# A change to a kernel

A Trainium2 kernel in Tile. Each change is traced through the code before it is run; then its result is given, and at the end why.

## The inputs

From the reference program:

~~~python
D_MODEL = 1024
BATCH = 1
SEQ = 256
DEPTH = 1
GLA_HEADS = 4
GLA_DK = D_MODEL // 8
GLA_DV = D_MODEL // 4
GLA_GATE_RANK = 16
GLA_GATE_TAU = 16.0
GLA_CHUNK = 64
GDN_HEADS = 8
GDN_DK = D_MODEL // 8
GDN_DV = D_MODEL // 8
GDN_CONV = 5
GDN_CHUNK = 64
N_GROUPS = 4
EXPERTS_PER_GROUP = 8
N_EXPERTS = N_GROUPS * EXPERTS_PER_GROUP
TOP_K = 2
D_EXPERT = D_MODEL // 4
MOE_BLOCK = 128
EPS = 1e-6
GLA_QK = GLA_HEADS * GLA_DK
GLA_V = GLA_HEADS * GLA_DV
GDN_QK = GDN_HEADS * GDN_DK
GDN_V = GDN_HEADS * GDN_DV
IN_SPLITS = (
    GLA_QK, GLA_QK, GLA_V, GLA_V,
    GLA_GATE_RANK, GLA_GATE_RANK,
    GDN_QK, GDN_QK, GDN_V, GDN_V,
    4 * GDN_HEADS,
    D_MODEL, D_MODEL,
)
D_IN = sum(IN_SPLITS)
DEPTH_2 = 2
RET_HEADS = 4
RET_HEAD_DIM = D_MODEL // 2 // RET_HEADS
RET_VALUE_DIM = D_MODEL // 2 // RET_HEADS
RET_CHUNK = 128
RET_WIDTH = RET_HEADS * RET_VALUE_DIM
WIN_Q_HEADS = 8
WIN_KV_HEADS = 2
WIN_HEAD_DIM = D_MODEL // 2 // WIN_Q_HEADS
WINDOW = 128
LN_EPS = 1e-5
def setup_inputs(seed=0):
    out = dict(first_inputs(seed))
    for name, value in second_inputs(seed + 1).items():
        if name != "x":
            out[name + "_2"] = value
    return out
def setup_inputs(seed=0):
    import zlib
    import numpy as np
    out = dict(_drawn_inputs(seed))
    spreads = {}
    factors = {'gdn_norm_w': 3.006,
     'ret_gn_gain_2': 23.306,
     'sink_logit_2': 34.142,
     'router_coarse_b_2': 26.691,
     'router_fine_b_2': 7.804}
    for name, (base, spread) in spreads.items():
        noise = np.random.default_rng([zlib.crc32(name.encode()), seed]).standard_normal(out[name].shape)
        drawn = base * np.exp(spread * noise) if base else spread * noise
        out[name] = jnp.asarray(drawn.astype(out[name].dtype))
    for name, factor in factors.items():
        out[name] = (out[name] * factor).astype(out[name].dtype)
    return out
~~~

## The kernel

This version passes the check below. Parts that the changes do not touch are left out, as marked.

~~~python
import math
from contextlib import ExitStack
import numpy as np
import concourse.bass as bass
import concourse.tile as tile
from concourse import mybir
from concourse._compat import with_exitstack
F32 = mybir.dt.float32
F32R = mybir.dt.float32r
I32 = mybir.dt.int32
AF = mybir.ActivationFunctionType
ALU = mybir.AluOpType
# ... lines 13 to 16 left out
D = 1024
KT = 8
EPS = 1e-6
LN_EPS = 1e-5
GN_EPS = 1e-6
NEG = -1e30
ALPHA = (2.0 * 2) ** 0.25
DIN = 9280
SLOTS = 64
NE = 32
WT0 = 6
WE = 14
WF = 10
LASTK = [[slice(0, 4), slice(4, KT)], [slice(0, 4), slice(4, 6), slice(6, KT)]]
LASTC = [slice(k * 256, (k + 1) * 256) for k in range(4)]
WL = (0,0,0,0,0)
WA = 5
# ... lines 34 to 40 stand in the diff
ORDER = "kkggqgqgvBgJvg"
C_GQ, C_GK, C_GV, C_GR = 0, 512, 1024, 2048
C_LR = 3072
C_DQ, C_DK, C_DV, C_DZ = 3104, 4128, 5152, 6176
C_DAB = 7200
C_MA, C_MB = 7232, 8256
def _pack(c):
    off, cols = {}, 0
    for k, v in c.items():
        off[k] = (cols, v.shape[1])
        cols += v.shape[1]
    return np.concatenate([np.asarray(v, np.float32) for v in c.values()], axis=1), off
def _constants():
    s = np.arange(P)[:, None]
    t = np.arange(P)[None, :]
    return _pack({"ident": s == t, "before": s < t, "ones": np.ones((P, P)),
# ... lines 57 to 87 left out
def _fourier_rows(w):
# ... lines 89 to 91 left out
    rows.append(np.concatenate([256 * g + k for g in range(4)]))
# ... lines 93 to 102 left out
class Kern:
    def __init__(self, ctx, tc, a, dbg=None):
# ... lines 105 to 112 left out
        self.chain = None
# ... lines 114 to 126 left out
    def rtile(self, dt=F32):
        pool = self.ring.pop(0)
        self.ring.append(pool)
# ... lines 130 to 132 left out
    def pj(self):
        return self.psA.tile([P, 2, 512], F32, name="pj", tag="pj")
    def pb(self):
        return self.psA.tile([P, 512], F32, name="pb", tag="pb")
    def ps(self, which=None):
        if which is None:
            which = self.pi = 1 - self.pi
        return self.psB.tile([P, 512], F32, name="ps", tag=f"ps{which}")
    def mm(self, *a, **k):
        ins = self.nc.tensor.matmul(*a, **k)
        return self.tc.keep_in_program_order(ins) if self.pin else ins
    def tr(self, out, src):
        ins = self.nc.tensor.transpose(out, src, self.ident)
        return self.tc.keep_in_program_order(ins) if self.pin else ins
    def split(self, pool, src, shape, tag, out=None, engine=None):
# ... lines 148 to 154 stand in the diff
            return f()
        with ExitStack() as es:
            es.enter_context(self.tc.high_priority())
            if engine in self.chain:
                es.enter_context(self.tc.issue_after(self.chain[engine]))
            ins = f()
        self.chain[engine] = ins.ins
        return ins
    def wsplit(self, wt, kt, n=512, out=None, engine=None):
        with self.tc.high_priority():
            return self.split(self.whl, wt[:, kt, 0:n], [P, n], "w", out, engine)
    def proj_tm(self, wt, hh, hl, n=512, order=range(KT), out=None, fill=None, ahead=()):
        ps = None
        if out is None:
            ps = self.pj()
            out = [ps[:, 0], ps[:, 1]]
        order = list(order)
        for i, kt in enumerate(order):
            wh, wl = ahead[i] if i < len(ahead) else self.wsplit(wt, kt, n)
            if fill is not None:
                fill(i)
            for tt in range(2):
                lh, ll = hh[:, kt, tt * P:(tt + 1) * P], hl[:, kt, tt * P:(tt + 1) * P]
                self.mm(out[tt][:, :n], lh, wh, start=i == 0, stop=False)
                self.mm(out[tt][:, :n], lh, wl, start=False, stop=False)
                self.mm(out[tt][:, :n], ll, wh, start=False, stop=i == KT - 1)
        return ps
    def proj_cm(self, wt, hh, hl, fill=None):
        ps = self.pj()
        for kt in range(KT):
            wh, wl = self.wsplit(wt, kt)
            if fill is not None:
                fill(kt)
            for i in range(4):
                o = ps[:, i // 2, (i % 2) * T:(i % 2 + 1) * T]
                cs = slice(i * P, (i + 1) * P)
                self.mm(o, wh[:, cs], hh[:, kt, :], start=kt == 0 and i % 2 == 0, stop=False, skip_group_check=True)
                self.mm(o, wh[:, cs], hl[:, kt, :], start=False, stop=False, skip_group_check=True)
                self.mm(o, wl[:, cs], hh[:, kt, :], start=False, stop=kt == KT - 1, skip_group_check=True)
        return ps
    def chunk(self, cm, wt, hh, hl, parts, rest, n=None):
        if self.chain is None:
            self.chain, self.todo = {}, []
        n = n or FILL[cm]
        def fill(q):
            for _ in range(min(n[q], len(self.todo))):
                self.todo.pop(0)()
        ps = (self.proj_cm if cm else self.proj_tm)(wt, hh, hl, fill=fill)
        self.todo += parts(ps) + [rest]
    def flush(self):
        while self.todo:
            self.todo.pop(0)()
    def load_w(self, w, c0, n=512, kp=False):
        t = self.rtile()
        v = t.rearrange("p (k c) -> p k c", k=KT)
        w = w.rearrange("(k p) c -> p k c", k=KT) if kp else w.rearrange("(p k) c -> p k c", k=KT)
        self.queue("sp", lambda: self.nc.sync.dma_start(v[:, :, :n], w[:, :, c0:c0 + n]))
        return v
    def transpose_split(self, src, hh, hl, cols, n=KT, scale=None):
        nc = self.nc
        for b in range(n // 2):
            ps = self.ps()
            pv = ps.rearrange("p (k t) -> p k t", k=2)
            for j in range(2):
                for tt in range(2):
                    nc.tensor.transpose(pv[:, j, tt * P:(tt + 1) * P], src[:, tt, cols(2 * b + j)], self.ident)
            if scale is None:
                ks = slice(2 * b, 2 * b + 2)
                last = nc.scalar.activation(hh[:, ks, :], pv, AF.Copy)
                nc.vector.tensor_tensor(hl[:, ks, :], pv, hh[:, ks, :].bitcast(F32), op=ALU.subtract)
                continue
            for j in range(2):
                kt = 2 * b + j
                last = nc.scalar.activation(hh[:, kt, :], pv[:, j, :], AF.Copy, scale=scale[:, kt:kt + 1])
                nc.vector.scalar_tensor_tensor(hl[:, kt, :], pv[:, j, :], scale[:, kt:kt + 1],
                                               hh[:, kt, :].bitcast(F32), op0=ALU.mult, op1=ALU.subtract)
        return last
    def rsqrt(self, out, ss, scale, eps, name):
# ... lines 233 to 238 left out
        for _ in range(3):
# ... lines 240 to 256 left out
    def mixer1(self):
# ... lines 258 to 261 left out
        m1 = outer.enter_context(tc.tile_pool(reuse_waits="tile", name="m1", bufs=1))
# ... lines 263 to 277 left out
        for o, src, n in ((0, C_LR, 16), (32, C_LR + 16, 16), (64, C_DAB, 32)):
            nc.sync.dma_start(ws[:, :, o:o + n], wv[:, :, src:src + n])
# ... lines 280 to 295 left out
        def bcast(dst, src, n):
            nc.gpsimd.dma_start(dst, bass.AP(tensor=src.tensor, offset=src.offset, ap=[[0, P], [1, n]]))
# ... lines 298 to 310 left out
        hh = m1.tile([P, KT, T], F32R, name="hh")
        hl = m1.tile([P, KT, T], F32R, name="hl")
# ... lines 313 to 320 left out
        for _ in range(WARM):
# ... lines 322 to 325 left out
        for tt in range(2):
            nc.scalar.activation(xn[:, tt, :], x[:, tt, :], AF.Square, accum_out=ss[:, tt:tt + 1])
            self.rsqrt(r[:, tt:tt + 1], ss[:, tt:tt + 1], 1.0 / D, EPS, f"n1{tt}")
            last = nc.vector.tensor_scalar(xn[:, tt, :], x[:, tt, :], r[:, tt:tt + 1], None, op0=ALU.mult)
        with tc.issue_after(last.ins):
            wsh, wsl = self.split(pe, ws, [P, KT, 96], "ws")
        self.first = self.transpose_split(xn, hh, hl, lambda kt: slice(kt, D, KT), scale=n1)
        pl = self.ps()
        for kt in range(KT):
            self.mm(pl[0:96, :T], wsh[:, kt, :], hh[:, kt, :], start=kt == 0, stop=False)
            self.mm(pl[0:96, :T], wsl[:, kt, :], hh[:, kt, :], start=False, stop=False)
            self.mm(pl[0:96, :T], wsh[:, kt, :], hl[:, kt, :], start=False, stop=kt == KT - 1)
        nc.vector.tensor_scalar(lrT, pl[0:64, :T], c1("onerow")[0:64, :], None, op0=ALU.add)
        dabT = pe.tile([P, T], F32, name="dabT")
        nc.scalar.activation(dabT[64:96, :], pl[64:96, :T], AF.Copy)
        pd = self.ps()
        for tt in range(2):
            nc.tensor.transpose(pd[:, tt * 32:tt * 32 + 32], dabT[64:96, tt * P:(tt + 1) * P],
                                self.ident[64:96, 64:96])
        nc.vector.tensor_copy(dab.rearrange("p t c -> p (t c)"), pd[:, 0:64])
        psc = self.ps()
        nc.tensor.transpose(psc[:, :120], cw, self.ident[:120, :120])
        nc.vector.tensor_copy(cwT, psc[:, :120])
        es.close()
        self.dump("dab", dab)
        dT = [self.big(f"dT{u}", [P, 2, 4, P]) if u < 2 else dp.tile([P, 2, 4, P], F32, name=f"dT{u}") for u in range(4)]
        self.gla(w_in, hh, hl, lrT, w2b, dab, alog, dtb, gnw, oa, dT)
        self.dump("oa", oa)
        gd = scr.enter_context(tc.tile_pool(reuse_waits="tile", name="gd", bufs=1, side="right"))
        gx = x.rearrange("p t (c w) -> p c t w", c=2)
        def gate(br, c, second, n=None):
            s = gx[:, c]
            wt = self.load_w(w_in, ((C_GR, C_DZ), (C_MA, C_MB))[second][br] + c * 512)
            th = self.cp.tile([P, 2, 512], F32, name="gth", tag="lngain") if second else s
            def parts(ps):
                def first():
                    self.queue("act", lambda: nc.scalar.activation(th, ps, AF.Tanh, scale=0.5))
                    if not second:
                        self.queue("dve", lambda: nc.vector.scalar_tensor_tensor(s, s, 1.0, ps, op0=ALU.add,
                                                                                 op1=ALU.mult))
                return [first]
            def rest():
                if not second:
                    if br == 1:
                        for tt in range(2):
                            sv = s[:, tt].rearrange("p (h d) -> p h d", h=4)
                            nc.gpsimd.tensor_tensor(sv, sv, gnw[:, None, 256:384].to_broadcast([P, 4, P]), op=ALU.mult)
                    return
                nc.vector.scalar_tensor_tensor(s, th, 1.0, s, op0=ALU.add, op1=ALU.mult)
                if br == 0:
                    cs = slice(c * 512, (c + 1) * 512)
                    nc.vector.tensor_tensor(oa[:, :, cs], oa[:, :, cs], s, op=ALU.mult)
            self.chunk(False, wt, hh, hl, parts, rest, n)
        gates = [(br, c, second) for br in range(2) for c in range(2) for second in range(2)]
        def more(n):
            for _ in range(n):
                gate(*gates.pop(0))
        self.gdn(gd, w_in, hh, hl, cwT, dT, ob, more)
        self.load_router(a["moe_w_group"][0], a["moe_w_router"][0], a["norm2_w"][0])
        cols = [("n2", a["norm2_w"][0], "(p k) -> p k", KT), ("nf", a["norm_f_w"], "(p k) -> p k", KT)]
        for l in range(2):
            for n in ("gain", "bias"):
                cols.append((f"1{l}" + n, a[f"ln1_{n}_2"][l], "(p k) -> p k", KT))
        for n in ("gain", "bias"):
            cols.append(("20" + n, a[f"ln2_{n}_2"][0], "(k p) -> p k", KT))
        cols.append(("gn", a["ret_gn_gain_2"][0], "(k p) -> p k", 4))
        for n, src, lay, k in cols:
            self.vec[n] = self.cp.tile([P, k], F32, name="v" + n)
            nc.gpsimd.dma_start(self.vec[n], src.rearrange(lay, k=k))
        self.vec["sink"] = self.cp.tile([P, 8], F32, name="vsink")
        bcast(self.vec["sink"], a["sink_logit_2"][0], 8)
        nc.gpsimd.tensor_scalar(self.vec["gn"], self.vec["gn"], 0.5, None, op0=ALU.mult)
# ... lines 398 to 402 left out
        def combine(c, tt):
            cs = slice(c * 512, (c + 1) * 512)
            for h in range(4 * c, 4 * c + 4):
                gs = slice(h * P, (h + 1) * P)
                self.queue("dve", lambda: nc.vector.scalar_tensor_tensor(
                    ob[:, tt, h, :], ob[:, tt, h, :], self.of[:, tt, h:h + 1], x[:, tt, gs], op0=ALU.mult, op1=ALU.mult))
            o = ob[:, tt, 4 * c:4 * c + 4].rearrange("p h d -> p (h d)")
            self.queue("dve", lambda: nc.vector.tensor_tensor(oa[:, tt, cs], oa[:, tt, cs], o, op=ALU.add))
        def turn(c):
            ps = self.pj().rearrange("p a (k t) -> p (a k) t", k=2)
            for k in range(4):
                for tt in range(2):
                    kt = 4 * c + k
                    self.tr(ps[:, k, tt * P:(tt + 1) * P], oa[:, tt, kt * P:(kt + 1) * P])
            def evacuate():
                ks = slice(4 * c, 4 * c + 4)
                self.queue("act", lambda: nc.scalar.activation(mh[c], ps, AF.Copy))
                self.queue("dve", lambda: nc.vector.tensor_tensor(ml[:, ks, :], ps, mh[c].bitcast(F32),
                                                                  op=ALU.subtract))
            return evacuate
        more(len(gates) - 1)
        ev = []
        self.todo += [lambda: combine(0, 0), lambda: combine(0, 1), lambda: ev.append(turn(0))]
        self.pin = True
        gate(*gates.pop(0), n=LASTF)
        (last, rest), self.todo = self.todo, []
        wts = [self.load_w(a["w_out"][0], c * 512, kp=True) for c in range(2)]
        po = self.pj()
        ps = [[po[:, 0], po[:, 1]], [self.ps(), self.ps()]]
        then = {(0, 0): lambda: ev.pop()(),
                (0, 1): lambda: (last(), rest(), combine(1, 0)),
                (1, 0): lambda: combine(1, 1),
                (1, 1): lambda: ev.append(turn(1)),
                (0, 2): lambda: ev.pop()()}
        class Mh:
            def __getitem__(self, k):
                return mh[k[1] // 4][k[0], k[1] % 4, k[2]]
        for c in range(2):
            for q in range(2):
                w = [self.wsplit(wts[c], 2 * q + j) for j in range(2)]
                then[c, q]()
                for tt in range(2):
                    self.out_products(ps[c][tt], Mh(), ml, w, q, tt, q == 0, False)
        ws = {}
        sh, sl = (m1.tile([P, 2, 2, 512], F32R, name="w" + t, tag=t) for t in ("hh", "hl"))
# ... lines 448 to 460 left out
        self.chain = None
# ... lines 462 to 467 left out
    def gla(self, w_in, hh, hl, lrT, w2b, dab, alog, dtb, gnw, oa, dT):
# ... lines 469 to 475 left out
        for d in range(2):
            l = g4.tile([P, 2, 512], F32, name=f"la{d}")
            s = g4.tile([P, 2, 512], F32, name=f"sp{d}")
            for tt in range(2):
# ... lines 480 to 483 left out
                nc.vector.scalar_tensor_tensor(s[:, tt, :], pz, 0.0, l[:, tt, :], op0=ALU.max, op1=ALU.subtract)
            la.append(l)
            sp.append(s)
# ... lines 487 to 496 left out
        for d in range(2):
            last = nc.scalar.activation(sp[d], sp[d], AF.Exp, scale=-1.0)
        nc.vector.tensor_scalar(w, u, 1.0, None, op0=ALU.add)
        with tc.issue_after(last.ins):
# ... lines 501 to 505 left out
        nc.vector.scalar_tensor_tensor(lg, z72[:, 64:72], 0.0, L72[:, 64:72], op0=ALU.min, op1=ALU.subtract)
# ... lines 507 to 511 left out
        nc.vector.scalar_tensor_tensor(lb, z[:, :, 16:32], 0.0, L[:, :, 16:32], op0=ALU.min, op1=ALU.subtract)
# ... lines 513 to 541 left out
        for d in range(2):
            nc.vector.tensor_tensor(la[d], la[d], sp[d], op=ALU.subtract)
# ... lines 544 to 547 left out
        for d in range(2):
# ... lines 549 to 562 left out
            ep.append(e1)
            en.append(e2)
            dec.append(dc)
# ... lines 566 to 575 left out
        ps = self.proj_cm(self.gq, hh, hl)
# ... lines 577 to 579 left out
        ps = self.proj_cm(self.load_w(w_in, C_GK), hh, hl)
# ... lines 581 to 584 left out
        for c in range(2):
            ps = self.proj_tm(self.load_w(w_in, C_GV + c * 512), hh, hl)
            nc.scalar.activation(v[:, :, c * 512:(c + 1) * 512], ps, AF.Copy)
        kk, psc = [], []
        for d in range(2):
# ... lines 590 to 597 left out
            psc.append(pS)
# ... lines 599 to 607 left out
            kk.append(la[d])
# ... lines 609 to 619 left out
        S = [{}, {}]
        prev = [None, None]
        for step in range(3):
            Sn = [g4.tile([P, 4, 256], F32, name=f"S{d}{step}", tag=f"S{d}{step}" if step else f"sp{d}")
                  for d in range(2)]
            for hp in range(2):
                pk = [self.ps(), self.ps()]
                for h in range(2):
                    hh_ = 2 * hp + h
                    for d in range(2):
                        c = step if d == 0 else 3 - step
# ... lines 631 to 634 left out
                for d in range(2):
                    c = step if d == 0 else 3 - step
                    if step == 0:
# ... lines 638 to 645 left out
            for d in range(2):
                c = step if d == 0 else 3 - step
# ... lines 648 to 651 left out
        for tt in range(2):
            for hp in range(2):
                po = self.ps()
                ops = []
                for h in range(2):
                    hh_ = 2 * hp + h
                    ops.append((slice(0, P), h, PT[:, tt * 4 + hh_, :], v[:, tt, hh_ * 256:(hh_ + 1) * 256]))
                    for d in range(2):
                        for hf in range(2):
                            c = 2 * tt + hf
                            if c in S[d]:
                                ops.append((slice(64 * hf, 64 * hf + 64), h, ep[d][:, hh_, c * 64:c * 64 + 64],
# ... lines 664 to 671 left out
                                         accum_out=ss[:, tt, hh_:hh_ + 1])
            self.rsqrt(rr[:, tt], ss[:, tt], 1.0 / 256, EPS, f"gla{tt}")
            for h in range(4):
                o = oa[:, tt, h * 256:(h + 1) * 256]
                nc.vector.scalar_tensor_tensor(o, o, rr[:, tt, h:h + 1], gnw[:, 0:256], op0=ALU.mult, op1=ALU.mult)
        es.close()
    def gdn(self, gd, w_in, hh, hl, cwT, dT, ob, more):
        nc, tc, sm, c1 = self.nc, self.tc, self.sm, self.c1
        ones = self.c("ones")
        qT = gd.tile([P, 8, T], F32, name="qT")
        kT = gd.tile([P, 8, T], F32, name="kT")
        ktok = gd.tile([P, 2, 8, P], F32, name="ktok")
        vtok = ob
        CT = gd.tile([P, 32, P], F32, name="CT")
        def conv(g, c, dst, rest):
# ... lines 687 to 694 stand in the diff
                            self.queue("act", lambda: nc.scalar.activation(dst[:, i, :], pv[:, i, :], AF.Copy, scale=wk))
                            continue
                        o = k - 2
                        t0, t1 = max(0, -o), min(T, T - o)
# ... lines 699 to 705 stand in the diff
            self.chunk(True, wt, hh, hl, parts, after)
        def inv_norm(src, name):
            sq = gd.tile([P, 4, T], F32, name="sq", tag="sq")
            nc.scalar.activation(sq, src, AF.Square)
            pss = self.ps()
            first = True
            for h in range(4):
                for tt in range(2):
                    self.mm(pss[:, tt * 4 + h:tt * 4 + h + 1], sq[:, h, tt * P:(tt + 1) * P], ones[:, 0:1],
                            start=first, stop=True, skip_group_check=True)
                    first = False
            r = sm.tile([P, 2, 4], F32, name=name)
            self.rsqrt(r.rearrange("p t h -> p (t h)"), pss[:, 0:8], 1.0, EPS, name)
            return r
        def bc4(ap):
# ... lines 721 to 750 left out
        def inverse():
# ... lines 752 to 765 left out
            for j in range(31, 0, -1):
# ... lines 767 to 770 left out
                nc.gpsimd.tensor_tensor(R[:, 0:j, j:32], R[:, 0:j, j:32], t, op=ALU.subtract)
            inv.update(R=R, Mt=Mt)
        def blocks():
            R, Mt = inv["R"], inv["Mt"]
            rD = self.dram.tile([2, 32, P, 32], F32, name="rD")
            self.queue("act", lambda: nc.scalar.activation(Mt, R.rearrange("p r c -> p c r"), AF.Copy))
            for k, s in enumerate((R, Mt)):
                self.queue("act", lambda: nc.scalar.dma_start(rD[k].rearrange("b (j r) c -> (b j) r c", j=4), s))
            ud = gd.tile([P, 32, 32], F32, name="UD", tag="M")
            td = gd.tile([P, 32, 32], F32, name="TD", tag="R")
            for d in range(2):
                bs = slice(16 * d, 16 * d + 16)
                for o, k in ((ud, d), (td, 1 - d)):
                    self.queue("sp", lambda: nc.sync.dma_start(o[:, bs, :], rD[k, bs].rearrange("b p c -> p b c")))
            inv.update(UD=ud, TD=td)
        rq = []
        def queries(hg, q4):
            rq.append(inv_norm(q4, f"rq{hg}"))
# ... lines 789 to 804 left out
        def joins():
# ... lines 806 to 861 left out
                pV3 = pV.rearrange("p (i t) -> p i t", i=8)
                for d in range(2):
                    f, s = (half[0], half[1]) if d == 0 else (half[1], half[0])
                    b = 16 * d + 8 * n
                    nc.vector.tensor_copy(CT[f, b:b + 8, s], pV3[f])
        def key_chunk(hg):
            kc = gd.tile([P, 4, T], F32, name="cch", tag="cch", bufs=2)
            conv(1, hg, kc, lambda: (keys(hg, kc), inverse() if hg else None))
        def query_chunk(hg):
            q4 = qT[:, 4 * hg:4 * hg + 4, :]
            conv(0, hg, q4, lambda: queries(hg, q4))
        def value_chunk(hg):
            vc = gd.tile([P, 4, T], F32, name="cch", tag="cch", bufs=2)
            conv(2, hg, vc, lambda: values(hg, vc))
        n = {"k": 0, "q": 0, "v": 0}
        for step in ORDER:
            if step == "g":
                more(1)
            elif step in "BJ":
                self.todo.append(blocks if step == "B" else joins)
            else:
                {"k": key_chunk, "q": query_chunk, "v": value_chunk}[step](n[step])
                n[step] += 1
        if ORDER[-1] == "v":
            self.flush()
        self.gdn_scan(gd, CT, dT, kT, qT, ktok, vtok, rq, ob)
    def gdn_scan(self, gd, CT, atn, kT, qT, ktok, vtok, rq, ob):
        nc, sm = self.nc, self.sm
        eG, neG, eT = self.eG, self.neG, self.eT
        def ps3():
            return self.ps().rearrange("p (i t) -> p i t", i=4)
        S, vn, vt, St = {}, {}, {}, {}
        for step in range(2):
            for hg in range(2):
                hs = slice(4 * hg, 4 * hg + 4)
                for d in range(2):
                    tt = step if d == 0 else 1 - step
                    u = 2 * hg + tt
                    ts = slice(tt * P, (tt + 1) * P)
                    r = vtok[:, tt, hs, :]
                    if step == 1:
                        pk = ps3()
                        for i in range(4):
                            self.mm(pk[:, i, :], kT[:, 4 * hg + i, ts], S[hg, d][:, i, :], start=i == 0, stop=True,
# ... lines 906 to 920 left out
                    if step == 0:
# ... lines 922 to 968 left out
    def load_router(self, wg, wr, gain, bias=None):
        nc, cp = self.nc, self.cp
        queue = nc.gpsimd if bias is None else nc.scalar
        rw = cp.tile([P, KT, 36], F32, name="rw", tag="rw")
        gk = cp.tile([P, KT], F32, name="rgk", tag="rgk")
        queue.dma_start(rw[:, :, 0:4], wg.rearrange("(k p) c -> p k c", k=KT))
        queue.dma_start(rw[:, :, 4:36], wr.rearrange("(k p) c -> p k c", k=KT))
        queue.dma_start(gk, gain.rearrange("(k p) -> p k", k=KT))
        self.rw = rw
        if bias is not None:
# ... lines 979 to 983 left out
            queue.dma_start(bk, lnb.rearrange("(k p) -> p k", k=KT))
            for ap, o, n in ((cb, 0, 4), (fb, 4, 32)):
                queue.dma_start(rb[:, o:o + n], bass.AP(tensor=ap.tensor, offset=ap.offset, ap=[[0, P], [1, n]]))
# ... lines 987 to 997 left out
    def moe(self, ep, w_gate, w_up, w_down, hd, name, scale, shift=None, rows=None, alpha=None, later=None,
            spill=NE // 2):
        nc, tc, x = self.nc, self.tc, self.x
        J = hd // P
# ... lines 1002 to 1007 left out
        xh = [self.big("xh", [P, D], F32R) for _ in range(2)]
# ... lines 1009 to 1012 left out
        rev, ones, before, iota64 = (self.c(n) for n in ("rev8", "ones", "before", "iota64"))
# ... lines 1014 to 1028 left out
        def turn(b, tt):
            pv = self.ps(1).rearrange("p (k t) -> p k t", k=4)
            for j in range(4):
                kt = 4 * b + j
                self.tr(pv[:, j, :], x[:, tt, kt * P:(kt + 1) * P])
            nc.vector.bn_stats(st[:, tt, b, :], x[:, tt, b * 512:(b + 1) * 512])
            h = ep.tile([P, 4, P], F32, name="xt", tag="hid", bufs=2)
            nc.scalar.activation(h, pv, AF.Copy)
            return h
        def logits(b, tt, h):
            if b == 0:
                pls.append(self.ps(0)[:, 0:36])
# ... lines 1041 to 1070 left out
        def normal(tt):
# ... lines 1072 to 1080 left out
            nc.gpsimd.tensor_tensor(xl[:, tt, :], n, xh[tt].bitcast(F32), op=ALU.subtract)
# ... lines 1082 to 1086 left out
        def gather(g):
            st = ST[g]
            o = mp.tile([P, KT, 4 * SLOTS], F32, name="xg", tag="xg")
            pv = [self.pb().rearrange("p (k s) -> p k s", k=2) for _ in range(4)]
            def passes(kts, srcs):
                for s, tt in srcs:
                    src = s[tt] if s is xh else s[:, tt]
                    for kt in kts:
                        self.mm(pv[kt // 2][:, kt % 2, :], src[:, kt:D:KT], st[:, tt].rearrange("p e s -> p (e s)"),
# ... lines 1096 to 1098 left out
            def rest():
# ... lines 1100 to 1115 left out
            return rest
# ... lines 1117 to 1121 left out
        with tc.high_priority():
            hs = [turn(0, tt) for tt in range(2)]
# ... lines 1124 to 1128 left out
        with tc.high_priority():
            h = turn(1, 0)
# ... lines 1131 to 1137 left out
        with tc.high_priority():
            h = turn(1, 1)
# ... lines 1140 to 1159 left out
        def load_pair(i):
# ... lines 1161 to 1164 left out
            last = i - NE // 2
            parts = lambda w: LASTK[w is w_up] if last == -1 else [slice(0, KT)]
            def down(vs):
                for cs in {-1: LASTC, -2: [slice(0, 512), slice(512, D)]}.get(last, [slice(0, D)]):
                    for e, v in zip(es, vs):
                        load(v[:, :, cs], w_down[e].rearrange(kv, k=J)[:, :, cs])
                return vs
            if hd == 256:
                out = []
                for e in es:
# ... lines 1175 to 1177 left out
                    out.append(v)
                v = self.rtile().rearrange("p (m k c) -> p m k c", m=2, k=J)
                return out, None, down([v[:, 0], v[:, 1]])
            out = []
            for w in (w_gate, w_up):
                vs = [self.rtile().rearrange("p (k c) -> p k c", k=KT) for _ in es]
                for ks in parts(w):
                    for e, v in zip(es, vs):
                        load(v[:, ks], w[e].rearrange(kv, k=KT)[:, ks])
                out.append(vs)
            return out + [down([self.rtile().rearrange("p (k c) -> p k c", k=J) for _ in es])]
# ... lines 1189 to 1198 left out
        def products(i, p, q):
            wgt, wup, _ = p["w"]
# ... lines 1201 to 1206 left out
            for po, kt, rhs in ops:
                for n in range(2):
                    c = 128 * u + 64 * n
                    last = self.mm(po[rows2[n]], xg[g][:, kt, c:c + 64], rhs(n), start=kt == 0, stop=kt == KT - 1,
                                   skip_group_check=True)
            return last
        def due(i):
# ... lines 1214 to 1221 left out
        def slots(i):
# ... lines 1223 to 1232 left out
            S = mp.tile([P, 2, P], F32R, name="S", tag="S", bufs=2)
# ... lines 1234 to 1238 left out
        def outputs(hT, wdn, wsl, yh, yl, cs):
            o = self.pb()[:, :cs.stop - cs.start]
            for j in range(J):
                for n in range(2):
                    self.mm(o[rows2[n]], hT[:, j, rows2[n]], wdn[n][:, j, cs], start=j == 0, stop=j == J - 1,
                            skip_group_check=True)
            act = nc.scalar.activation(yh[:, cs], o, AF.Copy, scale=wsl)
            pinned(nc.vector.scalar_tensor_tensor(yl[:, cs], o, wsl, yh[:, cs].bitcast(F32), op0=ALU.mult,
                                                  op1=ALU.subtract))
            return act
        def experts(i, p, fill):
# ... lines 1250 to 1255 left out
            fill(0)
            pt = self.ps(1)
            for j in range(J):
                last = self.tr(pt[:, j * P:(j + 1) * P], hid[:, j:hd:J])
            if i == NE // 2 - 1:
                self.warm(last, WT2)
            hT = mp.tile([P, J, P], F32, name="hT", tag="hT")
            nc.scalar.activation(hT.rearrange("p j s -> p (j s)"), pt[:, :J * P], AF.Copy)
            fill(1)
# ... lines 1265 to 1269 left out
            for c, cs in enumerate(halves):
                for tt in range(2):
                    pc = self.ps(1)
                    self.mm(pc, S[:, tt, :], yh[:, cs], start=True, stop=False)
                    last = self.mm(pc, S[:, tt, :], yl[:, cs], start=False, stop=True)
# ... lines 1275 to 1279 left out
                fill(2 + c)
                if i == NE // 2 - 1:
                    end_stats((c,))
            if i == NE // 2 - 1:
                self.warm(last, WE)
            return act
        def last_pair(i):
            def preload(c, bank):
                ts = [bank()[:, :256] for _ in range(2)]
# ... lines 1289 to 1303 left out
            for j in range(J):
                self.tr(pt[:, j * P:(j + 1) * P], hid[:, j:hd:J])
            hT = mp.tile([P, J, P], F32, name="hT", tag="hT")
            nc.scalar.activation(hT.rearrange("p j s -> p (j s)"), pt[:, :J * P], AF.Copy)
# ... lines 1308 to 1310 left out
            def add(c):
                cs = LASTC[c]
                far = c in px
                pc = px[c] if far else [self.ps(1)[:, :cs.stop - cs.start] for _ in range(2)]
# ... lines 1315 to 1331 left out
        def beyond():
            n = nc.values_load(cmi[0:1, 0:1], min_val=0, max_val=T)
            with tc.If(n > SLOTS):
# ... lines 1335 to 1337 left out
                for b in range(2):
                    pv = [self.pb().rearrange("p (k t) -> p k t", k=2) for _ in range(2)]
# ... lines 1340 to 1349 left out
                with tc.For_i(0, NE, 1) as e:
                    wc = mp.tile([P, 2, 1], F32, name="wc", tag="wc")
                    nc.vector.tensor_copy(wc, Wo[:, :, bass.ds(e, 1)])
                    ys = [[self.pb(), self.pb()] for _ in range(2)]
                    for j in range(J):
# ... lines 1355 to 1368 left out
                        for tt in range(2):
                            for hf_ in range(2):
                                self.mm(ys[tt][hf_], hv[:, tt * P:(tt + 1) * P], t3[:, hf_], start=j == 0,
                                        stop=j == J - 1)
# ... lines 1373 to 1384 left out
        with tc.issue_after(act.ins), tc.issue_after(dve.ins):
# ... lines 1386 to 1389 left out
            nc.vector.tensor_tensor(ge, lg[:, :, 0:4], bc(gm, 4), op=ALU.subtract)
            nc.vector.tensor_tensor(w2, m2, m1, op=ALU.subtract)
# ... lines 1392 to 1412 left out
            cm, cmi = tl("cm", [P, 1]), tl("cmi", [P, 1], I32)
            nc.vector.tensor_reduce(cm, pc[:, 0:32], axis=AX.X, op=ALU.max)
            nc.vector.tensor_copy(cmi, cm)
        if merged:
# ... lines 1417 to 1420 left out
            for i in range(NE // 2):
                nxt = {}
                def fill(q):
                    if q == 0 and i + 1 < NE // 2:
                        nxt.update(start(i + 1))
                        if due(i):
                            places(i // 2 + 1)
                            nxt["gather"] = gather(i // 2 + 1)
                            return
                    if not due(i):
                        qs = (q,)
                    elif q == 1:
                        nxt["gather"]()
                        return
                    else:
                        qs = (2 * q - 4, 2 * q - 3)
                    if nxt:
                        for k in qs:
                            products(i + 1, nxt, k)
                last = experts(i, p, fill)
                p = nxt
                if i == 2 and later is not None:
                    with tc.issue_after(last.ins):
                        later()
            self.pin = False
        else:
            for i in range(NE // 2 - 1):
# ... lines 1448 to 1452 left out
                for q in range(4):
                    last = products(i, p, q)
                if due(i):
                    places(i // 2 + 1)
                    with tc.issue_after(last.ins):
                        gather(i // 2 + 1)()
                last = experts(i, p, lambda q: None)
                if i == 2 and later is not None:
                    with tc.issue_after(last.ins):
                        later()
# ... lines 1463 to 1466 left out
    def keep_warm(self, n, ps=None):
        ps = self.ps() if ps is None else ps
        for _ in range(n):
            self.mm(ps[:, 0:P], self.ident, self.ident, start=True, stop=True, skip_group_check=True)
    def warm(self, after, n):
        ps = self.ps()
        with self.tc.issue_after(after.ins):
            for _ in range(n):
                self.mm(ps[:, 0:P], self.ident, self.ident, start=True, stop=True, skip_group_check=True)
    def open_moe(self, l):
# ... lines 1477 to 1479 left out
        if l == 0:
            self.steps = self.moe(ep, a["moe_w_gate"][0], a["moe_w_up"][0], a["moe_w_down"][0], 256, "1",
                                  scale=self.vec["n2"], later=lambda: self.load_router2(0))
        else:
            sc, sh = self.vec[f"1{l - 1}gain"], self.vec[f"1{l - 1}bias"]
            self.steps = self.moe(ep, *(a[f"expert_w_{n}_2"][l - 1] for n in ("gate", "up", "down")), 512, str(1 + l),
                                  scale=sc, shift=sh, rows=self.rows, alpha=ALPHA,
                                  later=lambda: self.load_router2(l), spill=NE // 4)
        next(self.steps)
    def rest_of_moe(self, mp):
        try:
            self.steps.send(mp)
        except StopIteration as e:
            return e.value
    def moe1(self):
        nc, tc, a, x = self.nc, self.tc, self.a, self.x
        with ExitStack() as es:
# ... lines 1497 to 1499 left out
            for _ in range(4):
                next(self.steps)
# ... lines 1502 to 1514 left out
    def row_bcast(self, b, src):
        nc = self.nc
        nc.gpsimd.dma_start(b[0:1, :], bass.AP(tensor=src.tensor, offset=src.offset, ap=[[D, 1], [1, D]]))
        nc.gpsimd.partition_broadcast(b, b[0:1, :])
        return b
    def ln_rows(self, which, l):
        return [self.row_bcast(self.big("ln" + n, [P, D]) if which == 2 else
                               self.cp.tile([P, D], F32, name="ln" + n, tag="ln" + n),
                               self.a[f"ln{which}_{n}_2"][l]) for n in ("gain", "bias")]
# ... lines 1524 to 1528 left out
    def residual_out(self, w, hh, hl, order, l, after):
        x = self.x
        wts = [self.load_w(w, c * 512, kp=True) for c in range(2)]
        lo = self.rtile(F32R).rearrange("p (k c) -> p k c", k=KT)
        step = lambda: next(self.steps)
# ... lines 1534 to 1539 left out
        self.chain = after
        ps = self.proj_tm(wts[0], hh, hl, order=order)
# ... lines 1542 to 1544 left out
        ps = self.pj()
        qs = [q // 2 for q in order[::2]]
        ws = {}
        for i, q in enumerate(qs):
            t = "w" + "hl"[i % 2]
            ws[q] = [self.wsplit(wts[1], 2 * q + j, out=(self.whl.tile([P, 512], F32R, name=t, tag=t), lo[:, 2 * i + j, :]))
                     for j in range(2)]
        self.chain = None
        for tt in range(2):
            for i, q in enumerate(qs):
                self.out_products(ps[:, tt], hh, hl, ws[q], q, tt, q == qs[0], q == qs[-1])
                if (tt, i) in ((0, 1), (0, 3), (1, 0), (1, 1)):
                    step()
# ... lines 1558 to 1564 left out
    def out_products(self, out, hh, hl, w, q, tt, first, last):
        for j, (wh, wl) in enumerate(w):
            lh, ll = hh[:, 2 * q + j, tt * P:(tt + 1) * P], hl[:, 2 * q + j, tt * P:(tt + 1) * P]
            self.mm(out, lh, wh, start=first and j == 0, stop=False)
            self.mm(out, lh, wl, start=False, stop=False)
            self.mm(out, ll, wh, start=False, stop=last and j == 1)
    def mixer2(self):
# ... lines 1572 to 1574 left out
        keep = es.enter_context(tc.tile_pool(reuse_waits="tile", name="mx2h", bufs=1))
# ... lines 1576 to 1595 left out
        hh = keep.tile([P, KT, T], F32R, name="hh")
        hl = keep.tile([P, KT, T], F32R, name="hl")
        wt = self.load_w(w_in, 2048)
        ahead = [self.wsplit(wt, kt, engine=nc.gpsimd) for kt in range(4)]
        self.transpose_split(x, hh, hl, lambda kt: slice(kt, D, KT), scale=self.vec["nf"])
# ... lines 1601 to 1605 left out
        def rope(out, src, j, q, dd, cos, sin):
            v = src.rearrange("p t (j q w d) -> p t j q w d", j=j, q=q, w=2)
# ... lines 1608 to 1610 left out
            for tt in range(2):
# ... lines 1612 to 1615 left out
                nc.vector.tensor_tensor(o1, o1, t[:, tt], op=ALU.subtract)
# ... lines 1617 to 1619 left out
        def to_channels(src, dst, n):
            for g in range(0, n, 2):
                pt = self.ps()
                m = min(2, n - g)
                for i in range(m):
                    for tt in range(2):
                        nc.tensor.transpose(pt[:, i * T + tt * P:i * T + (tt + 1) * P],
                                            src[:, tt, (g + i) * P:(g + i + 1) * P], self.ident)
                nc.scalar.activation(dst[:, g:g + m, :], pt[:, :m * T].rearrange("p (i t) -> p i t", i=m), AF.Copy)
        ps = self.proj_tm(wt, hh, hl, ahead=ahead)
        rope(rt, ps, 2, 4, 32, cos64, sin64)
        to_channels(rt, qbT, 4)
        ps = self.proj_tm(self.load_w(w_in, 2560, 256), hh, hl, 256)
# ... lines 1633 to 1639 left out
        def window(tt):
            po = self.ps()
            for pp in range(2):
# ... lines 1643 to 1657 left out
                nc.vector.tensor_tensor(m, skv[:, pp], m, op=ALU.subtract)
# ... lines 1659 to 1688 left out
        for i, dst in enumerate((qaT, kaT)):
            rt = mp.tile([P, 2, 512], F32, name="rt", tag="rt")
            ps = self.proj_tm(self.load_w(w_in, i * 512), hh, hl)
            rope(rt, ps, 1, 4, 64, cos128, sin128)
            to_channels(rt, dst, 4)
        ps = self.proj_tm(self.load_w(w_in, 1024), hh, hl)
        nc.scalar.activation(va, ps, AF.Copy)
        PT = []
        for hp in range(2):
# ... lines 1698 to 1705 left out
            for i in range(2):
# ... lines 1707 to 1713 left out
                PT.append(dm[:, i])
# ... lines 1715 to 1718 left out
        for tt in range(2):
# ... lines 1720 to 1728 left out
            for h in range(4):
                nc.vector.tensor_scalar(ya[:, tt, h * P:(h + 1) * P], py[:, h * P:(h + 1) * P],
                                        mv[:, tt, h, 0:1], rs[:, tt, h:h + 1], op0=ALU.subtract, op1=ALU.mult)
        ps = self.proj_tm(self.load_w(w_in, 1536), hh, hl)
# ... lines 1733 to 1737 left out
        ch = keep.tile([P, KT, T], F32R, name="ch", tag="hh")
        cl = keep.tile([P, KT, T], F32R, name="cl", tag="hl")
# ... lines 1740 to 1744 left out
    def mixer3(self):
# ... lines 1746 to 1748 left out
        keep = es.enter_context(tc.tile_pool(reuse_waits="tile", name="mx3h", bufs=1))
# ... lines 1750 to 1772 left out
        after = {"act": act.ins, "dve": dve.ins}
        xc = [self.big("xc", [P, 4, 256]) for _ in range(2)]
# ... lines 1775 to 1787 left out
        p128 = [self.ps(1) for _ in range(2)]
        yh = keep.tile([P, 2, 4, T], F32R, name="yTh")
        yl = keep.tile([P, 2, 4, T], F32R, name="yTl", tag="xT")
        for b in range(2):
# ... lines 1792 to 1805 left out
            nc.vector.tensor_tensor(y[:, 0, gs, :], pa, bs[:, gs, :], op=ALU.subtract)
# ... lines 1807 to 1809 left out
            nc.vector.tensor_tensor(yl[:, :, gs, :], y[:, :, gs, :], yh[:, :, gs, :].bitcast(F32), op=ALU.subtract)
# ... lines 1811 to 1814 left out
    def moe2(self, l):
        nc, tc, a, x = self.nc, self.tc, self.a, self.x
        with ExitStack() as es:
# ... lines 1818 to 1831 left out
            for c, cs in ((0, slice(0, 512)), (2, LASTC[2]), (3, LASTC[3])):
                v = px.get(c, [x[:, tt, cs] for tt in range(2)])
                nc.vector.tensor_scalar(x[:, 0, cs], v[0], mu[:, 0:1], r[:, 0:1], op0=ALU.subtract, op1=ALU.mult)
                nc.scalar.activation(x[:, 1, cs], v[1], AF.Identity, scale=r[:, 1:2], bias=nmr)
    def finish(self, mu, r, nmr, px):
# ... lines 1837 to 1845 left out
        for tt, cs in ((0, slice(0, 512)), (0, half), (1, slice(0, 512))):
            v = x[:, tt, cs]
            for w, s, g in [(v, v, gain[:, cs])] if cs != half else [(x[:, tt, LASTC[c]], px[c][tt], gain[:, LASTC[c]])
                                                                     for c in (2, 3)]:
                nc.vector.scalar_tensor_tensor(w, s, mu[:, tt:tt + 1], g, op0=ALU.subtract, op1=ALU.mult)
# ... lines 1851 to 1853 left out
    def ln_affine(self):
        for c in range(2):
            cs = slice(c * 512, (c + 1) * 512)
            for row, op in zip(self.rows, (ALU.mult, ALU.add)):
# ... lines 1858 to 1863 left out
    def ring_more(self, n=1):
# ... lines 1865 to 1867 left out
        es.callback(lambda: [self.ring.remove(pool) for _ in range(n)])
        return es
    def const_pool(self, src):
        es = ExitStack()
        pool = es.enter_context(self.tc.tile_pool(reuse_waits="tile", name="cst23", bufs=1))
        self.c2 = pool.tile(list(src.shape), F32, name="c2")
        self.nc.gpsimd.dma_start(self.c2, src)
# ... lines 1875 to 1895 left out
def kernel(**inputs):
# ... lines 1897 to 1901 left out
    given["w_fourier"] = _fourier_rows(given.pop("w_out_fourier_2")[0])
# ... lines 1903 to 1911 left out
~~~

## The check

Each version is built for the chip and then run in the instruction-level simulator with its race detector on. The run must end, and the outputs must be finite and agree with the reference within bounds. A version can fail by a data race, a semaphore race, a deadlock, NaN or inf, wrong values, a read of memory that it has not written, or a refusal by the build. The simulator fills memory that was never written with NaN and refuses most reads of bytes that still belong to an earlier tile. Tile gives a tile its slot at its first write; tiles of one tag take their slots in the order in which the code first writes them, while other ready work may be reordered; a deadlock over slots is found when the kernel is built.

## Change 1, to the kernel above

~~~diff
--- before.py
+++ after.py
@@ -34,7 +34,7 @@
 WT3 = 4
 RINGB = 5
 LASTF = (0, 0, 0, 0, 2, 1, 1, 1)
-FILL = {True: (0, 0, 1, 1, 1, 1, 1, 1), False: (0, 0, 1, 1, 1, 1, 1, 1)}
+FILL = {True: (1, 1, 1, 1, 1, 1, 1, 1), False: (1, 1, 1, 1, 1, 1, 1, 1)}
 WARM = 20
 WT1 = 8
 WT2 = 6
@@ -148,7 +148,8 @@
         nc = self.nc
         hi, lo = out or [pool.tile(shape, F32R, name=tag + t, tag=tag + t) for t in "hl"]
         self.queue("act", lambda: nc.scalar.activation(hi, src, AF.Copy))
-        self.queue("dve", lambda: (engine or nc.vector).tensor_tensor(lo, src, hi.bitcast(F32), op=ALU.subtract))
+        self.queue("pool" if engine else "dve",
+                   lambda: (engine or nc.vector).tensor_tensor(lo, src, hi.bitcast(F32), op=ALU.subtract))
         return hi, lo
     def queue(self, engine, f):
         if self.chain is None:
@@ -687,8 +688,8 @@
             wt = self.load_w(w_in, C_DQ + g * D + c * 512)
             def parts(ps):
                 pv = ps.rearrange("p a (k t) -> p (a k) t", k=2)
-                def tap(k):
-                    for i in range(4):
+                def tap(k, heads):
+                    for i in heads:
                         ct = g * 8 + c * 4 + i
                         wk = cwT[:, k * 24 + ct:k * 24 + ct + 1]
                         if k == 2:
@@ -699,7 +700,8 @@
                         self.queue("dve", lambda: nc.vector.scalar_tensor_tensor(
                             dst[:, i, t0:t1], pv[:, i, t0 + o:t1 + o], wk, dst[:, i, t0:t1], op0=ALU.mult,
                             op1=ALU.add))
-                return [lambda k=k: tap(k) for k in (2, 0, 1, 3, 4)]
+                two = (range(0, 2), range(2, 4))
+                return [lambda: tap(2, range(4))] + [lambda k=k, h=h: tap(k, h) for k in (0, 1, 3, 4) for h in two]
             def after():
                 nc.scalar.activation(dst, dst, AF.Silu)
                 rest()
~~~

### Trace

1. The diff, in order.
 - `FILL`: both tuples go from `(0, 0, 1, 1, 1, 1, 1, 1)` to eight ones. This touches how many queued closures `fill(q)` pops per k-tile in `chunk`.
 - `split`: the low-half subtraction is queued under key `"pool"` when `engine` is given, else `"dve"`. This touches the dictionary `self.chain`; operands are unchanged.
 - `conv.parts.tap`: takes `heads`, looping `for i in heads`. Tiles `dst`, `pv` (the `pj` PSUM tile) and `cwT` are indexed as before.
 - The returned list: 5 closures become 1 + 4·2 = 9.

2. Closure count against fill slots. Before, a conv chunk added 5 parts plus `rest`, 6 closures, and `(0,0,1,1,1,1,1,1)` sums to 6. Now it adds 9 + 1 = 10, and the fill sums to 8. Do leftovers accumulate, and does that strand a PSUM tile? `ORDER = "kkggqgqgvBgJvg"`. Gates add `[first]` plus rest, 2 closures.

3. Run the queue, assuming `more(1)` uses `n=None`, hence `FILL[False]`.
 - k0: todo empty, pops 0; ends with 10.
 - k1: pops 8, leaving 2 of k0 (tap 4 heads 2-3, and after); ends 12.
 - g: pops 8: k0's last 2, then 6 of k1; 4 left + 2 = 6.
 - g: pops 6; 2 left after adding.
 - q0: pops 2; adds 10.
 - g: pops 8; 2 + 2 = 4.
 - q1: pops 4; adds 10.
 - g: pops 8; 2 + 2 = 4.
 - v0: pops 4; adds 10; B makes 11.
 - g: pops 8, 3 left (v0's tap, after, B), +2 = 5; J makes 6.
 - v1: pops 6; adds 10.
 - g: pops 8; 2 + 2 = 4.
 `ORDER[-1]` is `"g"`, so `flush` is not called, and `gdn_scan` is traced with 4 closures in todo: v1's tap(4, 2..3), v1's `after`, and the gate's two.

4. Does `gdn_scan` need what v1's `after` does? `value_chunk(1)` passes `lambda: values(hg, vc)`. `vtok = ob`, and `gdn_scan` reads `r = vtok[:, tt, hs, :]` for hg = 1. `values` is in the omitted lines, but it receives `vc` and is the only printed route from the second value convolution to `vtok`. In the old code: v1 adds 6; final g pops 6, all of v1, so `after` ran before the scan. That explains why the flush is conditioned on the last letter being `"v"`: a trailing `"g"` was enough to drain a 6-closure chunk.

5. Check that old count from the start, to confirm the constants: k0 6; k1 pops 6, adds 6; g pops 6, adds 2; g pops 2, adds 2; q0 pops 2, adds 6; g pops 6, adds 2; q1, g alike; v0 pops 2, adds 6, B 7; g pops 6, leaves B, +2 = 3, J 4; v1 pops 4, adds 6; g pops 6, adds 2. At the scan only the gate remained. The old sums match exactly.

6. Could a call inside `gdn_scan` drain the queue first? It is called as `self.gdn_scan(gd, CT, dT, kT, qT, ktok, vtok, rq, ob)` without `more`. Its omitted lines could call `flush`, yet the printed guard places the only visible flush before the call. After `gdn`, `more(len(gates) - 1)` pops the leftovers late. By trace order the scan therefore reads vtok's heads 4..7 before `values(1, vc)`. Tile tracks dependencies in program order, so the read is not made to wait for a later write.

7. What do those bytes hold? `ob` is the tile also receiving the scan's output. Its creation and any earlier use are in omitted lines; `values(0, …)` writes only hg 0's heads. With no earlier writer shown, `vtok[:, tt, 4:8, :]` is unwritten: the simulator's NaN fill or a refusal of an unwritten read. Late `values` would also overwrite the scan's output, but the read comes first.

8. PSUM `pj` across chunks: two chunks can overlap. At k1's fill, k0's `pj` is live, as before. At the first g, `proj_tm` takes a third `pj` at its first matmul, while `fill(0)` and `fill(1)` before or around it emit k0's remaining tap and `after`. `fill(i)` precedes the matmuls in each trip, so `fill(0)` emits k0's final reader before the gate's first write. With two buffers, the slot is releasable; the pool's bufs line is omitted. No cycle is printed.

9. `"pool"` key: `after = {"act": ..., "dve": ...}` lacks it, but `if engine in self.chain` guards it. In `mixer2` the `engine=nc.gpsimd` use is SBUF to SBUF, so no PSUM operand reaches GpSimd. Nothing fails there.

10. Weighing: the pool key and head split preserve arithmetic. The stranded `after` of v1 is certain on every schedule, and its first consequence is the scan reading value tokens for heads 4..7 that nobody has written. The forecast is an unwritten-memory read.

Verdict before the run: it reads memory that it has not written, or goes out of bounds (chance of passing: 6 in 100).

### Result

The version read memory that it had not written, or went out of bounds.

~~~text
RuntimeError: Attempt to read data for sbuf tensor ob_120 (id: 21) accessed memory that's uninitialized
~~~

## Trying a fix

Steps 3, 4 and 7 found it: `ob_120` is `vtok`, and the 10-closure second value chunk meets an 8-slot `FILL`. The message gives no byte range. `values(1, vc)` must be traced before the scan; an unconditional `flush()` supplies that whatever the counts.

~~~diff
--- before.py
+++ after.py
@@ -885,6 +885,5 @@
                 {"k": key_chunk, "q": query_chunk, "v": value_chunk}[step](n[step])
                 n[step] += 1
-        if ORDER[-1] == "v":
-            self.flush()
+        self.flush()
         self.gdn_scan(gd, CT, dT, kT, qT, ktok, vtok, rq, ob)
     def gdn_scan(self, gd, CT, atn, kT, qT, ktok, vtok, rq, ob):
~~~

All four leftover closures, v1's last tap, its `after` and the gate's two, now precede the scan in first-in-first-out order. The later `more(1)` leaves two closures; with the three added, `LASTF` still pops five and leaves the expected pair. The new risk is the gate's Tanh and `th` moving before the scan, and a second fault in unprinted slot counts; the failing version got past its build, which favours passing. Chance of passing: 85 in 100.

The patched version passed the check.

The run confirms that with the queue drained before `gdn_scan` the check passes, with the split taps and both new `FILL` tuples kept; the patched version was not run on a chip. The patch cures the fault. It also moves the two closures of the gate that ends `ORDER` ahead of the scan, which the fault did not need, so it gives up their emission after it. Draining only through v1's `after` would do.

## Why change 1 failed

The rule comes from the code and from how Tile tracks dependencies: `fill(q)` pops at most `n[q]` closures, and in straight code like this a dependency that Tile adds can hold a read back only for a writer traced before it. Until the change, a conv chunk's 6 closures met a fill sum of 6, so a trailing "g" drained v1 and the guard on `flush` was harmless. A chip would be harmed too (not run): the code would consume whatever `ob` held instead of those values.

The trace in hindsight. The forecast was right. Steps 3 and 4 decided it, and their recount holds, as does the old count in step 5. Steps 4 and 7 and the fix rested on left-out lines for what `values` writes, and step 7 also for any earlier writer of `ob`; the message settles that unwritten bytes of `ob` were read, and the patched version, which only moves the drain, passes. Step 8 tested only the first gate: at the second, k1's last tap runs in `fill(2)`, after that gate's first matmuls are emitted, and the depth of `pj` is not printed. That the run got as far as a read error shows the build found no slot deadlock there.

To carry over. When a change alters the number of deferred closures, their order or the pops that drain them, recount those queued against the pops available before the first consumer of their result, and check whether the final drain is conditional.
